# Pre-sheared relative-bias strips in DRAM with one contiguous load per strip, and a refitted DMA and transpose cost model

A Trainium2 kernel in Tile, reviewed for correctness before it was run.

## The reference

~~~python
import math
import jax, jax.numpy as jnp
from jax import lax
import numpy as np
D_MODEL = 1024
BATCH = 1
SEQ = 512
DEPTH = 1
DEC_BATCH = 8
DEC_SEQ = 1
PAST_LEN = 1024
PAGE_SIZE = 128
D_MIX = D_MODEL
D_A = D_MIX // 2
D_B = D_MIX - D_A
H_A = 4
DV_A = D_A // H_A
DK_A = DV_A // 2
GATE_RANK = 16
GATE_TEMP = 16.0
GLA_CHUNK = 64
H_B = 8
HD_B = D_B // H_B
DILATED_GROUPS = ((128, 1), (512, 4), (2048, 16))
WINDOW = 2048
ATTN_BLOCK = 128
N_BUCKETS = 32
MAX_EXACT = 16
MAX_DISTANCE = 2048
LN_EPS = 1e-5
RMS_EPS = 1e-6
DEEPNORM_ALPHA = (2.0 * DEPTH) ** 0.25
DEEPNORM_BETA = (8.0 * DEPTH) ** -0.25
SPLITS = (H_A * DK_A, H_A * DK_A, D_A, GATE_RANK, D_A, D_B, D_B, D_B, D_B)
D_IN = 256 + 256 + 512 + 16 + 512 + 512 + 512 + 512 + 512
kernel_name = "hymba_gla_dilated_swa_deepnorm_step"
F32 = jnp.float32
def layer_norm(x, g, b):
    xf = x.astype(F32)
    mu = jnp.mean(xf, axis=-1, keepdims=True)
    var = jnp.mean(jnp.square(xf - mu), axis=-1, keepdims=True)
    return ((xf - mu) * lax.rsqrt(var + LN_EPS) * g.astype(F32) + b.astype(F32)).astype(x.dtype)
def t5_bucket(dist):
    d = jnp.maximum(dist.astype(F32), 1.0)
    log_b = MAX_EXACT + jnp.log(d / MAX_EXACT) / math.log(MAX_DISTANCE / MAX_EXACT) * (N_BUCKETS - MAX_EXACT)
    log_b = jnp.minimum(log_b.astype(jnp.int32), N_BUCKETS - 1)
    return jnp.where(dist < MAX_EXACT, dist, log_b)
def gla_chunked(q, k, v, log_a, s0, chunk):
    B, T = q.shape[:2]
    n = T // chunk
    def to_chunks(a):
        return a.astype(F32).reshape(B, n, chunk, H_A, a.shape[-1]).transpose(1, 0, 3, 2, 4)
    causal = jnp.tril(jnp.ones((chunk, chunk), dtype=bool))
    def step(state, inp):
        qc, kc, vc, gc = inp
        b = jnp.cumsum(gc, axis=2)
        diff = b[:, :, :, None, :] - b[:, :, None, :, :]
        decay = jnp.exp(jnp.where(causal[None, None, :, :, None], diff, -jnp.inf))
        att = jnp.einsum('bhtd,bhsd,bhtsd->bhts', qc, kc, decay)
        o = (jnp.einsum('bhts,bhsv->bhtv', att, vc)
             + jnp.einsum('bhtd,bhdv->bhtv', qc * jnp.exp(b), state))
        b_last = b[:, :, -1:, :]
        new_state = (jnp.exp(b_last[:, :, 0, :])[..., None] * state
                     + jnp.einsum('bhsd,bhsv->bhdv', kc * jnp.exp(b_last - b), vc))
        return new_state, o
    s_final, o = lax.scan(step, s0.astype(F32), (to_chunks(q), to_chunks(k), to_chunks(v), to_chunks(log_a)))
    return o.transpose(1, 0, 3, 2, 4).reshape(B, T, H_A, DV_A), s_final
def dilated_attention(q, k_all, v_all, q_idx, rel_bias):
    L = k_all.shape[1]
    scale = HD_B ** -0.5
    qf = q.astype(F32)
    ms, ss, outs = [], [], []
    for window, dil in DILATED_GROUPS:
        dist = jnp.arange(window // dil + 1, dtype=jnp.int32) * dil
        idx = q_idx[:, None] - dist[None, :]
        valid = idx >= 0
        idx_c = jnp.clip(idx, 0, L - 1)
        kg = jnp.take(k_all, idx_c, axis=1).astype(F32)
        vg = jnp.take(v_all, idx_c, axis=1).astype(F32)
        bias = rel_bias[t5_bucket(dist)].astype(F32).T
        logits = jnp.einsum('bqhd,bqjhd->bhqj', qf, kg) * scale + bias[None, :, None, :]
        logits = jnp.where(valid[None, None], logits, -jnp.inf)
        m = jnp.max(logits, axis=-1, keepdims=True)
        p = jnp.exp(logits - m)
        s = jnp.sum(p, axis=-1, keepdims=True)
        outs.append(jnp.einsum('bhqj,bqjhd->bhqd', p, vg) / s)
        ms.append(m)
        ss.append(s)
    m_all = jnp.maximum(jnp.maximum(ms[0], ms[1]), ms[2])
    wts = [s * jnp.exp(m - m_all) for m, s in zip(ms, ss)]
    out = (wts[0] * outs[0] + wts[1] * outs[1] + wts[2] * outs[2]) / (wts[0] + wts[1] + wts[2])
    return out.transpose(0, 2, 1, 3)
def prompt_dilated(q, k, v, rel_bias):
    B, S = q.shape[:2]
    nb = S // ATTN_BLOCK
    qb = q.reshape(B, nb, ATTN_BLOCK, H_B, HD_B).transpose(1, 0, 2, 3, 4)
    def body(args):
        blk, q_blk = args
        q_idx = blk * ATTN_BLOCK + jnp.arange(ATTN_BLOCK, dtype=jnp.int32)
        return dilated_attention(q_blk, k, v, q_idx, rel_bias)
    out = lax.map(body, (jnp.arange(nb, dtype=jnp.int32), qb))
    return out.transpose(1, 0, 2, 3, 4).reshape(B, S, H_B, HD_B)
def mixer_layer(x, s0, k_past, v_past, w_in, w_alpha2, b_alpha, gla_norm_g, w_out, ln_g, ln_b, rel_bias):
    B, T, _ = x.shape
    h = jnp.einsum('btd,de->bte', x, w_in)
    split_points = [int(c) for c in np.cumsum(SPLITS)[:-1]]
    qa, ka, va, za, ga, qb, kb, vb, gb = jnp.split(h, split_points, axis=-1)
    log_a = jax.nn.log_sigmoid((jnp.einsum('btr,rk->btk', za, w_alpha2) + b_alpha).astype(F32)) / GATE_TEMP
    qa = qa.reshape(B, T, H_A, DK_A) * (DK_A ** -0.5)
    ka = ka.reshape(B, T, H_A, DK_A)
    va = va.reshape(B, T, H_A, DV_A)
    log_a = log_a.reshape(B, T, H_A, DK_A)
    chunk = GLA_CHUNK if T % GLA_CHUNK == 0 else T
    o_a, s_new = gla_chunked(qa, ka, va, log_a, s0, chunk)
    o_a = o_a * lax.rsqrt(jnp.mean(jnp.square(o_a), axis=-1, keepdims=True) + RMS_EPS) * gla_norm_g.astype(F32)
    o_a = o_a.reshape(B, T, D_A)
    qb = qb.reshape(B, T, H_B, HD_B)
    kb = kb.reshape(B, T, H_B, HD_B)
    vb = vb.reshape(B, T, H_B, HD_B)
    if k_past is None:
        o_b = prompt_dilated(qb, kb, vb, rel_bias)
        keep = min(WINDOW, T)
        k_rows, v_rows = kb[:, T - keep:], vb[:, T - keep:]
    else:
        w_past = k_past.shape[1]
        k_all = jnp.concatenate([k_past, kb], axis=1)
        v_all = jnp.concatenate([v_past, vb], axis=1)
        q_idx = w_past + jnp.arange(T, dtype=jnp.int32)
        o_b = dilated_attention(qb, k_all, v_all, q_idx, rel_bias)
        k_rows, v_rows = kb, vb
    o_b = o_b.reshape(B, T, D_B)
    mix = jnp.concatenate([o_a * jax.nn.silu(ga.astype(F32)), o_b * jax.nn.silu(gb.astype(F32))], axis=-1)
    y = jnp.einsum('bte,ed->btd', mix.astype(x.dtype), w_out)
    x_new = layer_norm(DEEPNORM_ALPHA * x + y, ln_g, ln_b)
    return x_new, s_new, k_rows, v_rows
def setup_inputs(seed: int = 0) -> dict:
    key = jax.random.key(seed)
    ks = jax.random.split(key, 14)
    w_past = min(WINDOW, PAST_LEN)
    x_prompt = jax.random.normal(ks[0], (BATCH, SEQ, D_MODEL), F32)
    x_sample = jax.random.normal(ks[1], (DEC_BATCH, DEC_SEQ, D_MODEL), F32)
    state_gla = 0.5 * jax.random.normal(ks[2], (DEPTH, DEC_BATCH, H_A, DK_A, DV_A), F32)
    cache_k_win = jax.random.normal(ks[3], (DEPTH, DEC_BATCH, w_past, H_B, HD_B), F32)
    cache_v_win = jax.random.normal(ks[4], (DEPTH, DEC_BATCH, w_past, H_B, HD_B), F32)
    col_scale = np.ones((D_IN,), np.float32)
    offs = np.cumsum((0,) + SPLITS)
    col_scale[offs[2]:offs[3]] = DEEPNORM_BETA
    col_scale[offs[7]:offs[8]] = DEEPNORM_BETA
    w_in = jax.random.normal(ks[5], (DEPTH, D_MODEL, D_IN), F32) * (D_MODEL ** -0.5) * jnp.asarray(col_scale)
    w_alpha2 = jax.random.normal(ks[6], (DEPTH, GATE_RANK, H_A * DK_A), F32) * (GATE_RANK ** -0.5)
    b_alpha = 0.1 * jax.random.normal(ks[7], (DEPTH, H_A * DK_A), F32)
    gla_norm_g = 1.0 + 0.02 * jax.random.normal(ks[8], (DEPTH, DV_A), F32)
    w_out = jax.random.normal(ks[9], (DEPTH, D_MIX, D_MODEL), F32) * (D_MIX ** -0.5) * DEEPNORM_BETA
    ln_g = 1.0 + 0.02 * jax.random.normal(ks[10], (DEPTH, D_MODEL), F32)
    ln_b = 0.02 * jax.random.normal(ks[11], (DEPTH, D_MODEL), F32)
    rel_bias = 0.5 * jax.random.normal(ks[12], (N_BUCKETS, H_B), F32)
    return {"x_prompt": x_prompt, "x_sample": x_sample, "state_gla": state_gla,
            "cache_k_win": cache_k_win, "cache_v_win": cache_v_win,
            "w_in": w_in, "w_alpha2": w_alpha2, "b_alpha": b_alpha, "gla_norm_g": gla_norm_g,
            "w_out": w_out, "ln_g": ln_g, "ln_b": ln_b, "rel_bias": rel_bias}
def reference(x_prompt, x_sample, state_gla, cache_k_win, cache_v_win, w_in, w_alpha2, b_alpha,
              gla_norm_g, w_out, ln_g, ln_b, rel_bias):
    yp, ys = x_prompt, x_sample
    sp_l, ss_l, kp_l, vp_l, ks_l, vs_l = [], [], [], [], [], []
    for l in range(DEPTH):
        params = (w_in[l], w_alpha2[l], b_alpha[l], gla_norm_g[l], w_out[l], ln_g[l], ln_b[l], rel_bias)
        s0p = jnp.zeros((yp.shape[0], H_A, DK_A, DV_A), F32)
        yp, sp, kp, vp = mixer_layer(yp, s0p, None, None, *params)
        ys, ss, kn, vn = mixer_layer(ys, state_gla[l], cache_k_win[l], cache_v_win[l], *params)
        sp_l.append(sp); ss_l.append(ss); kp_l.append(kp); vp_l.append(vp); ks_l.append(kn); vs_l.append(vn)
    state_gla_prompt = jnp.stack(sp_l)
    state_gla_sample = jnp.stack(ss_l)
    k_win_prompt = jnp.stack(kp_l)
    v_win_prompt = jnp.stack(vp_l)
    k_win_sample_new = jnp.stack(ks_l)
    v_win_sample_new = jnp.stack(vs_l)
    return (yp, ys, state_gla_prompt, state_gla_sample, k_win_prompt, v_win_prompt, k_win_sample_new, v_win_sample_new)
_drawn_inputs = setup_inputs
def setup_inputs(seed=0):
    import zlib
    import numpy as np
    out = dict(_drawn_inputs(seed))
    spreads = {}
    factors = {'cache_k_win': 3.086, 'gla_norm_g': 8.0, 'ln_g': 2.857, 'ln_b': 2.83, 'rel_bias': 5.071}
    for name, (base, spread) in spreads.items():
        noise = np.random.default_rng([zlib.crc32(name.encode()), seed]).standard_normal(out[name].shape)
        drawn = base * np.exp(spread * noise) if base else spread * noise
        out[name] = __import__('jax').numpy.asarray(drawn.astype(out[name].dtype))
    for name, factor in factors.items():
        out[name] = (out[name] * factor).astype(out[name].dtype)
    return out
~~~

## The kernel before

This version passed the check below.

Parts that the change does not touch are left out, as marked.

~~~python
import math
from collections import defaultdict
from contextlib import ExitStack
import numpy as np
import concourse.bass as bass
import concourse.tile as tile
from concourse import mybir
from concourse._compat import with_exitstack
F32 = mybir.dt.float32
F32R = mybir.dt.float32r
I32 = mybir.dt.int32
BF16 = mybir.dt.bfloat16
U8 = mybir.dt.uint8
AF = mybir.ActivationFunctionType
ALU = mybir.AluOpType
AX = mybir.AxisListType
P = 128
DM = 1024
KT = DM // P
NP = 512
NB = 8
NT = NP + NB
TW = (NP // 2 + NB, NP // 2)
TS = (slice(0, TW[0]), slice(TW[0], NT))
TT = NP // P
Q0, QN = (0, P, TW[0], TW[0] + P), (P, P + NB, P, P)
HA, HB = 4, 8
GW = 256
ALPHA = 2.0 ** 0.25
LN_EPS = 1e-5
RMS_EPS = 1e-6
LEVELS = (32, 16, 8, 4, 2, 1)
CH = 64
NC = NP // CH
NEG = -1.0e30
OFF = dict(qa=0, ka=256, va=512, za=1024, ga=1040, qb=1552, kb=2064, vb=2576, gb=3088)
D_IN = 3600
C_ID = 0
C_ONE = 128
C_BLK = 129
C_E2 = 131
C_PN = 259
C_LN = 291
C_AV = 355
C_SG = 419
C_MB = 547
C_W = 675
C_M = len(LEVELS) * 32 + CH
T_N = 512
T_P = 768
T_R = 35
T_D = T_N + 128
T_W = T_D + 258
N_WARM = 7
ROWS = 66
SLOTS = dict(
    g=23,
    w=8, r=3,
    sv=4,
    pt=2, far=5, tp=2, vp=2,
    t2=2, st=3,
    pr=4,
    t1=5, ob=3,
    m=6)
BANKS = dict(d=3, s=3, t=2)
FROM_POOL = 2500.0
TO_PE, FROM_PE, OTHER, AFTER_DMA, WITHIN = 600.0, 250.0, 150.0, 500.0, 120.0
LATE = 1000.0
SWITCH = 140
RING = 8
PIECE = 256
SPARE = 800.0
ORDER = "qa0 qb0 qb1 qb2 qb3 kb0 kb1 vb0 kb2 kb3 gb0 vb1 gb1 gb2 va0 gb3 va1 ga0 ga1 ga2 ga3".split()
class Op:
    made = 0
    def __init__(self, eng, fn, args, kw):
        self.eng, self.fn, self.args, self.kw = eng, fn, args, kw
        Op.made += 1
        aps = [x for x in args if isinstance(x, bass.AP)]
        extra = [x for x in kw.values() if isinstance(x, bass.AP)]
        self.writes, self.reads = [aps[0]], aps[1:] + [x for k, x in kw.items() if isinstance(x, bass.AP) and k != "accum_out"]
        if "accum_out" in kw:
            self.writes.append(kw["accum_out"])
        if fn == "tensor_tensor_reduce":
            self.writes.append(self.reads.pop())
        n = max(size(x) for x in aps + extra)
        psum = any(x.tensor.space == bass.MemoryType.PSUM for x in aps)
        self.mode = None
        self.port = eng.name == "POOL" or (eng.name == "DVE" and len(aps) + len(extra) > 1 and not psum and n > 64)
        if fn == "dma_start":
            c = 640 if eng.name == "SP" else 100
            x = aps[aps[0].tensor.space == bass.MemoryType.DRAM]
            run = 4 * min(run_of(x) for x in aps)
            rate = 130 if run <= 128 else 175 if x.ap[0][1] <= 64 else 340 if run >= 4096 else 230
            self.xfer = max(4 * total(x) / rate, 200)
            self.late = 600 * (rate == 175)
        elif eng.name == "PE":
            m, n, slow = size(aps[1]), size(aps[2]), aps[2].dtype == F32
            self.mode = tuple(32 if x <= 32 else 64 if x <= 64 else P for x in (aps[1].ap[0][1], m if slow and fn != "transpose" else P))
            r0 = aps[1].offset // aps[1].ap[0][0] // 32
            c0 = aps[0].offset // aps[0].ap[0][0] // 32 if self.mode[1] < P else 0
            self.cells = [(r, k) for r in range(r0, r0 + self.mode[0] // 32) for k in range(c0, c0 + self.mode[1] // 32)]
            self.gap = 17 if slow and fn != "transpose" else 5
            if fn == "transpose":
                c = 109
            else:
                c = 2 * max(n * .8333 + 2, m * .83 + 5) if slow else max(n, 64) * .4167 + 11
        elif eng.name == "DVE":
            fast = fn in ("tensor_copy", "tensor_scalar", "memset") and not psum
            ptr = fn in ("tensor_scalar", "scalar_tensor_tensor") and any(size(x) == 1 for x in aps[1:]) and n > 1
            c = ((n / 2 if fast else n) + (155 if fn == "transpose" else 124 if ptr else 66)) / .96
        elif eng.name == "ACT":
            c = n / 1.2 + (52 if psum else 97) + 90 * (len(extra) + (fn == "mul" and len(aps) > 2))
        else:
            c = n * .87 if fn == "memset" else n * 2.15 + 100
        self.cost = c
def run_of(x):
    n = 1
    for step, c in reversed(x.ap[1:]):
        if step != n:
            break
        n *= c
    return n
def size(x):
    return math.prod(c for _, c in x.ap[1:])
def total(x):
    return math.prod(c for _, c in x.ap)
class Engine:
    def __init__(self, name, eng):
        self.name, self.eng, self.free = name, eng, 0.0
        self.port_from = self.port_to = self.last = 0.0
        self.mode, self.cells = None, {}
    def __getattr__(self, fn):
        return lambda *args, **kw: Op(self, fn, args, kw)
class Need:
    def __init__(self, tag, name, shape, dt=F32, spare=0):
        self.tags, self.name, self.shape, self.dt, self.spare = (tag,) if isinstance(tag, str) else tag, name, shape, dt, spare
class Pair:
    def __init__(self, *needs):
        self.needs = needs
class Batch(list):
    eng, mode, cells, port, gap = (property(lambda self, n=n: getattr(self[0], n)) for n in ("eng", "mode", "cells", "port", "gap"))
    cost = property(lambda self: sum(x.cost for x in self))
class At:
    def __init__(self, name, n=1):
        self.name, self.n = name, n
class Task:
    def __init__(self, gen, prio, seq):
        self.gen, self.prio, self.seq = gen, prio, seq
        self.item = self.heads = None
        self.done = False
class Plan:
    def __init__(self, nc):
        self.engines = {n: Engine(n, e) for n, e in (("PE", nc.tensor), ("DVE", nc.vector), ("ACT", nc.scalar),
                                                     ("POOL", nc.gpsimd), ("SP", nc.sync))}
        self.dma = 0.0
# ... lines 157 to 167 left out
    def share(self, x, n):
        self.shares[x.tensor.name] = n
    def free(self, *xs):
        for x in xs:
            name = x.tensor.name
            self.shares[name] = self.shares.get(name, 1) - 1
            if self.shares[name] == 0:
                last = {}
                for (_, eng), end in self.uses.pop(name, {}).items():
                    last[eng] = max(last.get(eng, 0.0), end)
                tag, (pool, t, _) = self.slot_of.pop(name)
                self.slots[tag].append((pool, t, last))
    def alloc(self, need):
        for i, tag in enumerate(need.tags):
            slots = self.slots[tag]
            if len(slots) > (need.spare if i == len(need.tags) - 1 else 0):
                s = min(slots, key=lambda s: max(s[2].values(), default=0.0))
                slots.remove(s)
                pool, t, last = s
                x = pool.tile(need.shape, need.dt, name=need.name, tag=t)
                self.slot_of[x.tensor.name] = (tag, s)
                whole = (True, 0, P, 0, 1 << 30)
                self.uses[x.tensor.name] = {(whole, e): end for e, end in last.items()}
                return x
        return None
    @staticmethod
    def region(x, write):
        if x.tensor.space == bass.MemoryType.DRAM:
            return (write, 0, 1, 0, 1)
        step, n = x.ap[0]
        b = 1 if x.dtype == U8 else 2 if x.dtype == BF16 else 4
        pitch = math.prod(x.tensor.shape[1:])
        k = step // pitch if b == 4 and step % pitch == 0 else 1
        p, f = divmod(x.offset, step // k)
        return (write, p, p + (n - 1) * k + 1, f * b, (f + 1 + sum((c - 1) * s for s, c in x.ap[1:])) * b)
    def ready(self, op):
        t = 0.0
        for write, aps in ((False, op.reads), (True, op.writes)):
            for x in aps:
                _, p0, p1, f0, f1 = self.region(x, write)
                bank = x.tensor.space == bass.MemoryType.PSUM
                for ((w, q0, q1, g0, g1), e), end in self.uses[x.tensor.name].items():
                    same = e == op.eng.name
                    if w and write and x.tensor.space == bass.MemoryType.DRAM:
                        continue
                    if not same and bank or (w if same else w or write) and p0 < q1 and q0 < p1 and f0 < g1 and g0 < f1:
                        if same:
                            lat = WITHIN if e in ("DVE", "ACT") else 0.0
                        else:
                            lat = AFTER_DMA if e == "SP" else FROM_POOL if e == "POOL" else TO_PE if op.eng.name == "PE" else FROM_PE if e == "PE" else OTHER
                        t = max(t, end + lat)
        return t
    def advance(self, t):
# ... lines 221 to 223 left out
        while True:
# ... lines 225 to 243 left out
            if isinstance(t.item, Batch):
                t.heads, t.item = [(t.item, max(self.ready(op) for op in t.item))], None
                return True
            if isinstance(t.item, (Op, tuple)):
# ... lines 248 to 250 left out
                return True
    def run(self):
        while self.tasks:
            best = None
            for t in sorted(self.tasks, key=lambda t: (t.prio, t.seq)):
                if not self.advance(t):
                    continue
                for op, ready in t.heads:
                    start = self.begin(op, ready)
                    if op.mode and t.prio < 100:
                        start = max(start, ready + SPARE)
                    key = (start, t.prio, t.seq)
                    if best is None or key < best[0]:
# ... lines 264 to 269 left out
            t = best[1]
            op, ready = min(t.heads, key=lambda h: self.begin(*h) + h[0].cost)
            t.heads = None
            for op in op if isinstance(op, Batch) else (op,):
                self.issue(op, self.begin(op, ready))
    def begin(self, op, ready):
        eng = op.eng
        if op.mode:
            if op.mode == eng.mode:
                return max(ready, eng.last + op.gap, *(eng.cells.get(x, 0.0) for x in op.cells))
            return max(ready, eng.free)
        start = max(eng.free, ready, self.ring[0] if op.fn == "dma_start" else 0.0)
        if op.port:
            other = self.engines["DVE" if eng.name == "POOL" else "POOL"]
# ... lines 284 to 286 left out
    def issue(self, op, start):
        eng = op.eng
        end = start + op.cost
        if op.mode:
            if op.mode != eng.mode:
                end += max(0.0, eng.free + SWITCH - start)
                eng.mode, eng.cells = op.mode, {}
            eng.last = start
            eng.cells.update((x, end) for x in op.cells)
        eng.free = max(eng.free, end)
        if op.port:
            eng.port_from, eng.port_to = start, end
        unit = "SP" if op.fn == "dma_start" else eng.name
        if unit == "SP":
            end = 300 + LATE * (self.dma > start + 1300) + op.late
            self.dma = max(self.dma, start + 1300) + op.xfer * (1.0 if start < 2700 else .8 if start < 9000 else 1)
            end += self.dma
            self.ring = self.ring[1:] + [end]
        for write, aps in ((False, op.reads), (True, op.writes)):
            for x in aps:
                self.uses[x.tensor.name][self.region(x, write), unit] = end
        getattr(eng.eng, op.fn)(*op.args, **op.kw)
        self.issued += 1
@with_exitstack
def trunk(ctx: ExitStack, tc: tile.TileContext, xT, xp, xs, state, ck, cv, w_in, wab, gnorm,
# ... lines 312 to 314 left out
    PS = bass.MemoryType.PSUM
    Op.made = 0
    plan = Plan(nc)
    T, V, S, G, D = (plan.engines[n] for n in ("PE", "DVE", "ACT", "POOL", "SP"))
    const = ctx.enter_context(tc.tile_pool(name="const", bufs=1))
    buf = ctx.enter_context(tc.tile_pool(name="buf", bufs=1))
    acc = ctx.enter_context(tc.tile_pool(name="acc", bufs=1, space=PS))
    dram = ctx.enter_context(tc.tile_pool(name="dram", bufs=1, space=bass.MemoryType.DRAM))
# ... lines 323 to 329 left out
    def cst(name, shape, dt=F32):
        return const.tile(shape, dt, name=name)
    def rsqrt(o, x, scale, eps, between=None):
        n = size(x)
        t = yield Need("m", "newton", [P, 2 * n])
        t, half = t[:x.ap[0][1], :n], t[:x.ap[0][1], n:]
        if between:
            yield S.activation(o, x, AF.Ln, scale=scale, bias=ln_eps)
# ... lines 338 to 356 left out
        yield V.tensor_tensor(lo, raw, hi.bitcast(F32), op=ALU.subtract)
    cf = cst("cf", [P, C_E2])
    ident = cf[:, C_ID:C_ID + P]
    one = cf[:, C_ONE:C_ONE + 1]
    blk = cf[:, C_BLK:C_BLK + 2]
    cm_w = cst("cm", [P, C_M // 4], I32)
    cm = cm_w.bitcast(U8)[:, :len(LEVELS) * 32].rearrange("p (l t) -> p l t", t=32)
    cm_d = cm_w.bitcast(U8)[:, len(LEVELS) * 32:]
    gn = cst("gn", [P, 1])
    keep = cst("keep", [P, P])
    same = cst("same", [P, P])
    rb_w = cst("rb", [ROWS, ROWS], F32R)
    rb = rb_w[:, :64].rearrange("p (b h) -> p b h", b=NB)
    ka_s, qa_s = cst("ka_s", [P, 2, NB]), cst("qa_s", [P, 2, NB])
    la_s = cst("la_s", [P, 2, NB])
    dg = cst("dg", [P, TT * HA])
    el = cst("el", [P, 2, NC])
    ssq, rmss = cst("ssq", [P, TT * HA]), cst("rmss", [P, TT * HA])
    q_s, k_s = cst("q_s", [P, 4, NB]), cst("k_s", [P, 4, NB])
    q_rows = cst("q_rows", [32, P])
    vnt, vat = cst("vnt", [P, 4, NB]), cst("vat", [P, 4, NB])
    lt_w = cst("lt", [P, 130])
    lt = lt_w[:, :P].rearrange("p (k r) -> p k r", k=2)
    sums_s, pn_r = cst("sums_s", [ROWS, 2]), cst("pn_r", [ROWS, 32])
    o_pv, o_bs, o_as = cst("o_pv", [P, 4, NB]), vnt, cst("o_as", [P, NB * HA])
    yts = lt[:, 0, :].rearrange("p (m b) -> p m b", b=NB)
    ga_s, gb_s = cst("ga_s", [P, 4, NB]), cst("gb_s", [P, 4, NB])
    tabr = dram.tile([HB, T_R, T_P], F32, name="tabr")
    vad = dram.tile([NB, 512], F32, name="vad")
    qsd = dram.tile([NB, 512], F32, name="qsd")
    psd_s = dram.tile([64, 256], F32, name="psd_s")
    B = {}
    def make(key, need, n=1):
        B[key] = yield need
        if n > 1:
            plan.share(B[key], n)
        mark(key)
    class Group:
        def __init__(self, src, c0, name, width):
            self.src, self.c0, self.name, self.w = src, c0, name, width
            self.more = 2 if name == "wo0_" else 0
            self.parts = width // P
            self.kk = KT // self.parts
            self.n = KT if width == P else 512 // width
            self.hi, self.lo, self.tiles = [], [], []
        def at(self, k):
            return At(self.name, k // self.n + 1)
        def load(self, i):
            raw = yield Need("r", f"raw{i}_{self.name}", [P, self.kk, self.w])
            k = (i * self.kk + KT // 2 * (self.src is w_out)) % KT
            rows = self.src[k * P:(k + self.kk) * P, self.c0:self.c0 + self.w]
            yield D.dma_start(raw, rows.rearrange("(k p) n -> p k n", p=P))
            raws.append((self, i, raw))
            mark("raw")
        def part(self, name):
            tags = ("w",)
            if self.src is w_out:
                tags += ("sv",) * (plan.marks["sample"] == 2) + ("pt",) * (plan.marks["ob1"] == 4) + ("g",)
            return (yield Need(tags, name + self.name, [P, self.kk, self.w + self.more], F32R, spare=tags[-1] == "g"))
        def split(self, i, raw):
# ... lines 417 to 425 left out
            if self.more:
                s, e = wsum[:, i * self.kk:(i + 1) * self.kk], slice(self.w, self.w + self.more)
                yield V.tensor_reduce(s, raw[:, :, :GW], axis=AX.X, op=ALU.add)
                s = s[:, :, None].to_broadcast([P, self.kk, self.more])
                yield V.tensor_copy(a[:, :, e], s)
                yield V.tensor_tensor(b[:, :, e], s, a[:, :, e].bitcast(F32), op=ALU.subtract)
# ... lines 432 to 463 left out
    FIRST = (("x", 0, TS[0]), ("w", 0, 1), ("x", 0, TS[1]), ("w", 1, 2), ("x", 1, TS[0]), ("x", 1, TS[1]),
             ("w", 2, 3), ("x", 2), ("w", 3, 4), ("x", 3), ("w", 4, 6), ("x", 4), ("x", 5), ("w", 6, 8), ("x", 6), ("x", 7))
    ka_raw = []
    def first_loads():
        za = w_in[:, OFF["za"]:OFF["za"] + 16].rearrange("(k p) n -> p k n", p=P)
        for n, a, *b in FIRST:
# ... lines 470 to 474 left out
            else:
# ... lines 476 to 480 left out
                if a == 0:
                    nc.scalar.preload_act_table_set("natural_log_exp_and_others")
            mark("first")
        yield D.dma_start(zw[:, :, 14:30], za)
        yield D.dma_start(wz, wab[None, 66:].to_broadcast([4, 32, 256]))
        mark("zw")
        yield D.dma_start(cf, c_f[:, :C_E2])
        add(weight_loads(), 14.7)
        B["rb_raw"] = yield Need("t1", "rb_raw", [64, NB, HB])
        for i in range(2):
            yield D.dma_start(B["rb_raw"][i * 32:i * 32 + 32], rel_bias[:, None, :].to_broadcast([32, NB, HB]))
        yield D.dma_start(cm_w, c_m)
        mark("const")
# ... lines 494 to 496 left out
    def first_splits():
        late = None
        for j, (n, a, *b) in enumerate(FIRST):
            yield At("first", max(j + 1, 2))
            if n == "x":
                c = b[0] if b else slice(0, NT)
# ... lines 503 to 509 left out
                else:
                    yield from split(xraw[a // 2][:, a % 2, c], xh[a][:, c], xl[a][:, c])
                    mark("xs")
                    if late:
                        yield late[0](*late[1:], op=ALU.subtract)
                        late = None
                        free(ka_raw[0])
                        mark("kas")
            else:
# ... lines 519 to 536 left out
                elif a == 1:
                    yield V.tensor_copy(hi, raw)
                    late = V.tensor_tensor, lo, raw, hi.bitcast(F32)
                    continue
                else:
# ... lines 542 to 612 left out
    def by_tile(x, n=4):
        return bass.AP(tensor=x.tensor, offset=x.offset, ap=[[P, n], [n * P, NB], [1, P]])
    def into(key, own, m, scale):
        def evac(ps, u):
# ... lines 617 to 652 left out
    def dense():
# ... lines 654 to 657 left out
        pk = {}
        first = ("ka0", "ka1", "qa1")
        for u in range(2):
            for n in first:
                pk[n, u] = yield bank(("d", "s"), f"ps_{n}{u}")
        by_part = [(n, i) for i in range(3) for n in ("qa1", "ka0", "ka1")]
# ... lines 664 to 681 left out
        yield from make("qa", Need("g", "qa", [P, 2, NP]), 2)
        for n in first:
            for u in range(2):
                add((into("ka", ka_s, int(n[2]), 1.0) if n[0] == "k" else into("qa", qa_s, 1, 0.125))(pk[n, u], u), 2)
# ... lines 686 to 701 left out
    def gate_decay(pz):
# ... lines 703 to 714 left out
                             start=m == 0, stop=m == 1, skip_group_check=True) for m in range(2) for j in range(TT))
        free(zT, wz)
        zv = [x[:, :2 * QN[1]].rearrange("p (m t) -> p m t", m=2) for x in zp]
        lv, bv = (x[:, :2 * NP].rearrange("p (m t) -> p m t", m=2) for x in (la, b))
        ls = la[:, 2 * NP:].rearrange("p (m b) -> p m b", m=2)
        parts_ = [(zv[j][:, :, :P], lv[:, :, j * P:j * P + P], lv[:, :, j * P:j * P + P]) for j in range(TT)]
        parts_.append((zv[1][:, :, P:], ls, la_s))
        for j in (0, 1, 4, 2, 3):
            z, o, to = parts_[j]
            if j == 1:
                yield S.activation(ls, parts_[4][0], AF.Abs)
            if j != 4:
                yield S.activation(o, z, AF.Abs)
            yield S.activation(o, o, AF.Exp, scale=-1.0)
            yield S.activation(o, o, AF.Ln, bias=1.0)
            yield V.scalar_tensor_tensor(to, z, 0.0, o, op0=ALU.min, op1=ALU.subtract)
            if j == 4:
                mark("la_s")
                continue
            if j != 1:
                free(zp[j])
            for m in range(2):
                yield V.tensor_tensor_scan(bv[:, m, j * P:j * P + P], keep, lv[:, m, j * P:j * P + P], 0.0, ALU.mult, ALU.add)
        free(zp[1], la)
        mark("b")
    def bias_table():
        yield At("const")
        tab = dram.tile([HB, T_P], F32, name="tab")
        raw = yield Need("g", "ct_raw", [66, T_D])
        yield D.dma_start(raw, c_t[:, :T_D])
        ct = yield Need("g", "ct", [66, T_D], F32R)
        yield V.tensor_copy(ct, raw)
        free(raw)
        tsb = yield Need("g", "tsb", [HB, T_P])
        yield V.memset(tsb[:, T_N:T_P - P], NEG)
        yield At("rb")
        for c, to in ((slice(0, T_N), slice(0, T_N)), (slice(T_N, T_D), slice(T_P - P, T_P))):
            pt = yield bank("t", "ps_tab")
            yield T.matmul(pt[:HB, :c.stop - c.start], rb[:, 0, :], ct[:, c], start=True, stop=True)
            yield copy(tsb[:, to], pt[:HB, :c.stop - c.start])
            free(pt)
        yield D.dma_start(tab, tsb)
        free(ct, tsb)
        yield D.dma_start(tabr, tab[:, None, :].to_broadcast([HB, T_R, T_P]))
        mark("tab")
    def gla_levels():
        yield At("b")
        for n in ("ks0", "ks1"):
            yield At("zero_" + n)
        b, qa, ka = B["b"], B["qa"], B["ka"]
        B["qs"] = yield Need("g", "qs", [P, 2, 2, NP // 2])
        made = []
        for li, h in enumerate(LEVELS):
            W = NP // (2 * h)
            bv = b.rearrange("p (w x) -> p w x", x=2 * h)
            d = yield Need("g", f"d{h}", [P, 2 * NP])
            dv = d.rearrange("p (m w u h) -> p m w u h", m=2, u=2, h=h)
            if h > 1:
                yield V.tensor_tensor(d.rearrange("p (w x) -> p w x", x=2 * h), bv,
                                      bv[:, :, h - 1:h].to_broadcast([P, 2 * W, 2 * h]), op=ALU.subtract)
            else:
                bm = b.rearrange("p (m w u h) -> p m w u h", m=2, u=2, h=h)
                yield V.tensor_tensor(dv[:, :, :, 1, :], bm[:, :, :, 1, :], bm[:, :, :, 0, :], op=ALU.subtract)
            yield S.activation(dv[:, :, :, 1, :], dv[:, :, :, 1, :], AF.Exp, scale=1.0 / 16)
            if h > 1:
                yield S.activation(dv[:, :, :, 0, :], dv[:, :, :, 0, :], AF.Exp, scale=-1.0 / 16)
            yield At("ka_done", 4)
            yield At("qa_done", 4)
            yield At("level", li // 2)
            qv = qa.rearrange("p m (w u h) -> p m w u h", u=2, h=h)
            kv = ka.rearrange("p m (w u h) -> p m w u h", u=2, h=h)
# ... lines 786 to 802 left out
    def gla_level(made):
# ... lines 804 to 812 left out
        for h2 in range(2):
            for i, (li, h, _, _) in enumerate(made):
                x = ps[h2][:, i * 8 * w:(i + 1) * 8 * w].rearrange("p (c w) -> p c w", w=w)
                o = B["near"][:, h2].rearrange("p c (w u h) -> p c w u h", u=2, h=h)[:, :, :, 1, :]
                mk = cm[:, li, :].rearrange("p (w h) -> p w h", h=h)[:, None].to_broadcast([P, 8, 32 // h, h])
                yield V.copy_predicated(o, mk, x.rearrange("p c (w h) -> p c w h", h=h))
                mark("level_done")
            free(ps[h2])
    def gla_diagonal():
# ... lines 822 to 838 left out
        for h2 in range(2):
            yield V.tensor_tensor(B["near"][:, h2], eye[:, None, :].to_broadcast([P, 8, CH]),
                                  dg.rearrange("p (c u) -> p c u", u=2)[:, :, h2:h2 + 1].to_broadcast([P, 8, CH]), op=ALU.mult)
        free(eye)
        mark("dg")
    def gla_state():
# ... lines 845 to 851 left out
        for c in (slice(0, NC), slice(NC, 2 * NC)):
            yield V.tensor_tensor(kdw[:, c], bw[:, c, CH - 1:CH].to_broadcast([P, NC, CH]), bw[:, c], op=ALU.subtract)
        yield S.activation(kd, kd, AF.Exp, scale=1.0 / 16)
        for m in range(2):
# ... lines 856 to 1027 left out
            yield copy(B[f"v{i}"][:, t, :], ps)
            free(ps)
            mark(f"vb{i}")
        return evac_f, evac
    def values_turn(g):
        yield At(f"vb{g}", 4)
        vp = yield Need("vp", f"vp{g}", [P, 2, GW])
        B[f"vp{g}"] = vp
        x = B[f"v{g}"]
        step = x.ap[0][0]
        for r in range(4):
            yield D.dma_start(vp[r * 32:r * 32 + 32], bass.AP(tensor=x.tensor, offset=x.offset + r * step, ap=[[4 * step, 32], [GW, 2], [1, GW]]))
            mark(f"vp{g}")
        free(x)
    def values_store(g):
        yield At(f"vb{g}", 4)
        yield D.dma_start(vw_p[:, g * GW:g * GW + GW].rearrange("(t p) c -> p t c", p=P), B[f"v{g}"])
        free(B[f"v{g}"])
    def strips():
        yield At("tab")
        yield At("qb", 1)
        for h0, pi in ((0, 0), (0, 1), (4, 0), (4, 1)):
            for h in range(h0, h0 + 4):
                yield At(f"kb{h // 2}{pi}")
                strip = yield Need("st", f"strip{h}{pi}", [P, 256 + 64 * pi])
                plan.share(strip, 2)
                B["strip", h, pi] = strip
                row = tabr[h]
                yield D.dma_start(strip[:, 64 * pi:], bass.AP(tensor=row.tensor, offset=row.offset + T_N - P - 1, ap=[[T_P - 1, 4], [T_P - 4, 32], [1, 256]]))
                if pi:
                    yield D.dma_start(strip[:, :64], bass.AP(tensor=row.tensor, offset=row.offset + T_P - P + 31, ap=[[0, 4], [T_P - 1, 32], [1, 64]]))
                mark(f"strip{h}{pi}")
    def scores(m, pi):
        qt = (2 * pi, 2 * pi + 1)
        for v in range(2):
            yield At(f"strip{2 * m + v}{pi}")
        yield At(f"qb{m}{pi}")
        for u in range(pi + 1):
            yield At(f"kb{m}{u}")
        every = [(v, q) for v in range(2) for q in (qt if pi else qt[:1])]
        pr = yield Pair(*(Need("pr", f"pr{2 * m + v}{q}", [P, 256 + 32 * (q - 1) if pi else 384]) for v, q in every))
        ps = yield Pair(*(bank(("s", "d"), f"ps_s{2 * m + v}{q}") for v, q in every))
        pr, ps = ({(v, q): z[every.index((v, q if pi else qt[0]))] for v in range(2) for q in qt} for z in (pr, ps))
        kp, qx, qk = B[f"kp{m}"], [B[f"q{x}{m // 2}"] for x in "hl"], B[f"qk{m // 2}"]
        far = [32 * max(q - 1, 0) for q in range(TT)]
        cols = {q: slice(P, 384) if q == 1 else slice(0, P if q == 0 else 256 + far[q]) for q in qt}
        yield Batch(T.matmul(ps[v, q][:, cols[q].start + far[q]:cols[q].stop], qx[a][v * 64:v * 64 + 64, m % 2, q * P:q * P + P],
                             kp[v * 64:v * 64 + 64, b, max(q - 1, 0) * P:(q + 1) * P], start=i == 0 and q != 1, stop=i == 2, skip_group_check=True)
                    for q in qt for i, (a, b) in enumerate(((0, 0), (0, 1), (1, 0))) for v in range(2))
        if pi:
            yield Batch(T.matmul(ps[v, q][r * 32:r * 32 + 32, :far[q]], qk[v * 64:v * 64 + 64, 0, m % 2, (q - 2) * P + r * 32:(q - 2) * P + r * 32 + 32],
                                 qk[v * 64:v * 64 + 64, 1, m % 2, r:(q - 1) * P:4],
                                 start=False, stop=True, skip_group_check=True) for q in qt for v in range(2) for r in range(4))
            free(qk)
        free(kp, *qx)
        for v in range(2):
            if not pi:
                plan.share(ps[v, qt[0]], 2)
# ... lines 1086 to 1088 left out
    def softmax(h, q, ps_all, pr_all, cols):
        ps, pr = ps_all[:, cols], pr_all[:, cols]
        pi, j = q // 2, q % 2
        n, far = cols.stop - cols.start, 32 * max(q - 1, 0)
        strip = B["strip", h, pi]
        ms = yield Need("m", f"ms{h}{q}", [P, 2])
        mx, sums = ms[:, 0:1], ms[:, 1:2]
        yield V.tensor_tensor_reduce(pr, ps, strip[:, 256 + 64 * pi - n:], -1.0, 3.0e38, ALU.add, ALU.min, mx)
        free(ps_all, strip)
        yield S.activation(pr, pr, AF.Exp, bias=mx, scale=-1.0, accum_out=sums)
        yield V.reciprocal(sums, sums)
# ... lines 1100 to 1105 left out
        if far:
# ... lines 1107 to 1114 left out
            if far == 32:
                yield V.tensor_tensor(to.rearrange("p (r i) -> p r i", i=32), x[:, None, :].to_broadcast([P, 4, 32]),
                                      same.rearrange("p (r i) -> p r i", i=32), op=ALU.mult)
            else:
                yield V.tensor_tensor(to.rearrange("p (k r i) -> p k r i", r=4, i=32),
                                      x.rearrange("p (k i) -> p k i", i=32)[:, :, None, :].to_broadcast([P, 2, 4, 32]),
                                      same.rearrange("p (r i) -> p r i", i=32)[:, None].to_broadcast([P, 2, 4, 32]), op=ALU.mult)
            free(tp)
        pt = yield bank("t", f"ps_pt{h}{q}")
# ... lines 1124 to 1131 left out
    def weighted(g, pi):
# ... lines 1133 to 1142 left out
        pts = [B[f"pt{h // 2}{pi}"][:, h % 2] for h in hs]
        soon, both, late = (0, P), (0, 256), (P, 256)
        if pi:
            far = [B[f"far{h}"] for h in hs]
            parts_ = [(vp, 0, far, 0, both), (vp, 1, far, 256, late), (v, 1, pts, 0, soon), (v, 2, pts, P, both), (v, 3, pts, 384, late)]
        else:
            parts_ = [(v, 0, pts, 0, both), (v, 1, pts, 256, late)]
        yield Batch(T.matmul(pv[h % 2 * 64:h % 2 * 64 + 64, h // 2 * GW + c0:h // 2 * GW + c1], x[:, k, h * 64:h * 64 + 64],
                             p[h][:, c:c + c1 - c0], start=n == 0 and h < 2, stop=n == len(parts_) - 1, skip_group_check=True)
# ... lines 1152 to 1162 left out
    def sample_queries():
# ... lines 1164 to 1166 left out
        for bi in range(NB):
            past = yield Need("sv", f"past{bi}", [P, 2, 512])
            yield D.dma_start(past, ck[bi])
            qbc = yield Need("t2", f"qbc{bi}", [P, 512])
            yield D.dma_start(qbc, qsd[bi:bi + 1, :].to_broadcast([P, 512]))
            add(sample_logit(bi, past, qbc), 17.8)
    def sample_logit(bi, past, qbc):
# ... lines 1174 to 1182 left out
    def sample_softmax():
# ... lines 1184 to 1198 left out
        free(prod)
        yield V.tensor_tensor(l32[:32, :64].rearrange("p (r u) -> p r u", u=2), ln_new[:, None, :].to_broadcast([32, 32, 2]),
                              m32.rearrange("p (r u) -> p r u", u=2), op=ALU.mult)
        raw = yield Need("t1", "cts_raw", [66, T_W - T_D])
# ... lines 1203 to 1214 left out
        mx_s, sum_s = cst("mx_s", [64, 1]), cst("sum_s", [64, 1])
        yield V.tensor_reduce(mx_s, sl_, axis=AX.X, op=ALU.max, negate=True)
        p_s = yield Need("t2", "p_s", [64, 257])
        yield S.activation(p_s, sl_, AF.Exp, bias=mx_s, accum_out=sum_s)
# ... lines 1219 to 1235 left out
    def sample_values():
        yield At("psd_s")
        for bi in range(NB):
            vv = yield Need("sv", f"vv{bi}", [P, 2, 512])
            yield D.dma_start(vv, cv[bi])
            pb = yield Need("sv", f"pb{bi}", [P, 4, 256])
            row = psd_s[bi * 8:bi * 8 + 8, :]
            for h2 in range(2):
                yield D.dma_start(pb[h2 * 64:h2 * 64 + 64],
                                  bass.AP(tensor=row.tensor, offset=row.offset + h2 * 256, ap=[[0, 64], [512, 4], [1, 256]]))
            add(sample_value(bi, vv, pb), 10.8)
        mark("sv_free")
# ... lines 1248 to 1258 left out
    def sample_past():
# ... lines 1260 to 1275 left out
        yield V.memset(qx, 0.0)
        qx_d = bass.AP(tensor=qx.tensor, offset=qx.offset, ap=[qx.ap[0], [130, NB // 2], [64, 2], [32, 2], [1, 2]])
        for m in range(2):
            yield V.tensor_tensor(qx_d[:, :, :, m], qd[:, m, :].rearrange("p (c d) -> p c d", d=2)[:, :, :, None].to_broadcast([P, NB // 2, 2, 2]),
                                  blk[:, None, None, :].to_broadcast([P, NB // 2, 2, 2]), op=ALU.mult)
        free(tmp)
        s4s = []
# ... lines 1283 to 1293 left out
    def sample_state():
        yield At("vat_out")
        for i in range(2):
# ... lines 1297 to 1300 left out
            for h2 in range(2):
                yield D.dma_start(v4[h2 * 64:h2 * 64 + 64],
                                  bass.AP(tensor=vad.tensor, offset=vad.offset + 4 * i * 512 + h2 * P,
                                          ap=[[0, 64], [512, 4], [256, 2], [1, P]]))
            for bb in range(4):
                bi = i * 4 + bb
# ... lines 1307 to 1419 left out
    def ln_rows():
        yield At("y0_done", 1)
        for n, src in (("gamma", ln_g), ("beta", ln_b)):
            B[n] = yield Need("g", n, [P, DM])
            yield D.dma_start(B[n], src.to_broadcast([P, DM]))
            mark("ln")
    def residual(t):
# ... lines 1427 to 1684 left out
_OUTS = [((512, 1024), (1, 512, 1024)), ((8, 1024), (8, 1, 1024)), ((256, 128), (1, 1, 4, 64, 128)),
         ((2048, 128), (1, 8, 4, 64, 128)), ((512, 512), (1, 1, 512, 8, 64)), ((512, 512), (1, 1, 512, 8, 64)),
         ((8, 512), (1, 8, 1, 8, 64)), ((8, 512), (1, 8, 1, 8, 64))]
def kernel(x_prompt, x_sample, state_gla, cache_k_win, cache_v_win, w_in, w_alpha2, b_alpha, gla_norm_g,
# ... lines 1689 to 1693 left out
    A = np.asarray
# ... lines 1695 to 1714 left out
    for name, a in ins.items():
        a = np.ascontiguousarray(a)
        arrays[f"in_{name}_dram"] = a
        args.append(nc.dram_tensor(f"in_{name}_dram", a.shape, _mybir.dt.from_np(a.dtype), kind="ExternalInput").ap())
    for i, (shape, _) in enumerate(_OUTS):
        args.append(nc.dram_tensor(f"out_{i}_dram", shape, F32, kind="ExternalOutput").ap())
# ... lines 1721 to 1725 left out
~~~

## The change

The bias strips for prompt attention used to be read diagonally from 35 replicas of the table row, with one or two DMAs per strip. This version shears the table once in DRAM. Four copies of the near table at pitch `T_R` and four copies of the far table feed `tabx`, which holds every head's strip in its final [128, 320] layout, so each strip becomes one plain load with long contiguous rows. The planner's DMA cost now follows run length and the number of engines that the outer dimension allows, and the cost of a VectorE transpose is lowered.

~~~diff
--- before.py
+++ after.py
@@ -47,9 +47,10 @@
 C_W = 675
 C_M = len(LEVELS) * 32 + CH
 T_N = 512
 T_P = 768
-T_R = 35
+T_R = T_P + 4
+T_S = 320
 T_D = T_N + 128
 T_W = T_D + 258
 N_WARM = 7
 ROWS = 66
@@ -90,11 +91,12 @@
         if fn == "dma_start":
             c = 640 if eng.name == "SP" else 100
             x = aps[aps[0].tensor.space == bass.MemoryType.DRAM]
             run = 4 * min(run_of(x) for x in aps)
-            rate = 130 if run <= 128 else 175 if x.ap[0][1] <= 64 else 340 if run >= 4096 else 230
-            self.xfer = max(4 * total(x) / rate, 200)
-            self.late = 600 * (rate == 175)
+            run = min(run, 4096)
+            k = max(j for j in range(1, 17) if all(outer(x) % j == 0 for x in aps))
+            self.xfer = 4 * total(x) / run * max(13, 8.4 + .0368 * run) / k
+            self.late = 0
         elif eng.name == "PE":
             m, n, slow = size(aps[1]), size(aps[2]), aps[2].dtype == F32
             self.mode = tuple(32 if x <= 32 else 64 if x <= 64 else P for x in (aps[1].ap[0][1], m if slow and fn != "transpose" else P))
             r0 = aps[1].offset // aps[1].ap[0][0] // 32
@@ -107,9 +109,9 @@
                 c = 2 * max(n * .8333 + 2, m * .83 + 5) if slow else max(n, 64) * .4167 + 11
         elif eng.name == "DVE":
             fast = fn in ("tensor_copy", "tensor_scalar", "memset") and not psum
             ptr = fn in ("tensor_scalar", "scalar_tensor_tensor") and any(size(x) == 1 for x in aps[1:]) and n > 1
-            c = ((n / 2 if fast else n) + (155 if fn == "transpose" else 124 if ptr else 66)) / .96
+            c = ((n / 2 if fast else n) + (92 if fn == "transpose" else 124 if ptr else 66)) / .96
         elif eng.name == "ACT":
             c = n / 1.2 + (52 if psum else 97) + 90 * (len(extra) + (fn == "mul" and len(aps) > 2))
         else:
             c = n * .87 if fn == "memset" else n * 2.15 + 100
@@ -120,8 +122,10 @@
         if step != n:
             break
         n *= c
     return n
+def outer(x):
+    return next((c for _, c in x.ap if c != 1), 1)
 def size(x):
     return math.prod(c for _, c in x.ap[1:])
 def total(x):
     return math.prod(c for _, c in x.ap)
@@ -380,9 +384,9 @@
     sums_s, pn_r = cst("sums_s", [ROWS, 2]), cst("pn_r", [ROWS, 32])
     o_pv, o_bs, o_as = cst("o_pv", [P, 4, NB]), vnt, cst("o_as", [P, NB * HA])
     yts = lt[:, 0, :].rearrange("p (m b) -> p m b", b=NB)
     ga_s, gb_s = cst("ga_s", [P, 4, NB]), cst("gb_s", [P, 4, NB])
-    tabr = dram.tile([HB, T_R, T_P], F32, name="tabr")
+    tabx = dram.tile([HB, P, T_S], F32, name="tabx")
     vad = dram.tile([NB, 512], F32, name="vad")
     qsd = dram.tile([NB, 512], F32, name="qsd")
     psd_s = dram.tile([64, 256], F32, name="psd_s")
     B = {}
@@ -738,9 +742,10 @@
         free(zp[1], la)
         mark("b")
     def bias_table():
         yield At("const")
-        tab = dram.tile([HB, T_P], F32, name="tab")
+        tab = dram.tile([HB, 4 * (T_R - 1)], F32, name="tab")
+        tabf = dram.tile([HB, 4, P], F32, name="tabf")
         raw = yield Need("g", "ct_raw", [66, T_D])
         yield D.dma_start(raw, c_t[:, :T_D])
         ct = yield Need("g", "ct", [66, T_D], F32R)
         yield V.tensor_copy(ct, raw)
@@ -752,11 +757,15 @@
             pt = yield bank("t", "ps_tab")
             yield T.matmul(pt[:HB, :c.stop - c.start], rb[:, 0, :], ct[:, c], start=True, stop=True)
             yield copy(tsb[:, to], pt[:HB, :c.stop - c.start])
             free(pt)
-        yield D.dma_start(tab, tsb)
+        yield D.dma_start(bass.AP(tensor=tab.tensor, offset=tab.offset, ap=[[4 * (T_R - 1), HB], [T_R, 4], [1, T_N]]),
+                          tsb[:, None, :T_N].to_broadcast([HB, 4, T_N]))
+        yield D.dma_start(tabf, tsb[:, None, T_P - P:].to_broadcast([HB, 4, P]))
         free(ct, tsb)
-        yield D.dma_start(tabr, tab[:, None, :].to_broadcast([HB, T_R, T_P]))
+        for src, first, row, step, c, n in ((tab, T_N - P - 1, T_R - 1, -4, T_S - 256, 256), (tabf, 31, P, -1, 0, T_S - 256)):
+            yield D.dma_start(bass.AP(tensor=tabx.tensor, offset=tabx.offset + c, ap=[[32 * T_S, 4 * HB], [T_S, 32], [1, n]]),
+                              bass.AP(tensor=src.tensor, offset=src.offset + first, ap=[[row, 4 * HB], [step, 32], [1, n]]))
         mark("tab")
     def gla_levels():
         yield At("b")
         for n in ("ks0", "ks1"):
@@ -1051,12 +1060,9 @@
                 yield At(f"kb{h // 2}{pi}")
                 strip = yield Need("st", f"strip{h}{pi}", [P, 256 + 64 * pi])
                 plan.share(strip, 2)
                 B["strip", h, pi] = strip
-                row = tabr[h]
-                yield D.dma_start(strip[:, 64 * pi:], bass.AP(tensor=row.tensor, offset=row.offset + T_N - P - 1, ap=[[T_P - 1, 4], [T_P - 4, 32], [1, 256]]))
-                if pi:
-                    yield D.dma_start(strip[:, :64], bass.AP(tensor=row.tensor, offset=row.offset + T_P - P + 31, ap=[[0, 4], [T_P - 1, 32], [1, 64]]))
+                yield D.dma_start(strip, tabx[h][:, T_S - 256 - 64 * pi:])
                 mark(f"strip{h}{pi}")
     def scores(m, pi):
         qt = (2 * pi, 2 * pi + 1)
         for v in range(2):
~~~

## The check

The check is the build for the chip, then a run in the instruction-level simulator with its race detector on. The run must end, and the outputs must be finite and agree with the reference within bounds. The ways it can end:

A. it passes
B. a data race: two accesses to the same memory (SBUF, PSUM or DRAM) that nothing orders, a PSUM bank conflict among them
C. a semaphore race: a wait that different increments can meet, or an increment or clear that is not ordered with a wait and can change what the wait sees
D. deadlock or hang: instructions wait on each other for ever, whether the build finds the cycle, the simulator stops, or the run times out
E. NaN or inf turns up in an output or on the way
F. wrong values: finite, but they differ from the reference by more than the check allows
G. a read of memory that was never written or still holds another tile's data, or an access out of bounds
H. the build refuses the kernel: no space, an operand or instruction that the hardware rules do not allow, or a check of the builder such as low-precision accumulation
I. the chip stops the program with an error

## The review, before the run

**Near-table indices.** The old read was `offset + T_N - P - 1` with steps `[T_P - 1, 4], [T_P - 4, 32], [1, 256]`. Modulo 768 that is column 383 - r - 4i + c.

The new read of `tab` uses first 383, outer step `T_R - 1` = 771 over 32 (h, r) pairs, step -4 over i, and 256 columns. Since 4·771 = 3084 is the row pitch of `tab`, pair (h, r) lands at 3084h + 771r. Relative to copy r at 772r, the column is again 383 - r - 4i + c, so the shear is right. Columns range from 256 to 638. The largest index within a row is 2316 + 638 = 2954, below 3084, so the read stays in bounds.

**Near-table contents: least trust.** `tsb` has three parts:
- 0..511 is the near bias.
- 512..639 is NEG, from `V.memset(tsb[:, T_N:T_P - P], NEG)`.
- 640..767 is the far table.

The old code stored all 768 columns with `D.dma_start(tab, tsb)`. The new store is `ap=[[4 * (T_R - 1), HB], [T_R, 4], [1, T_N]]` from `tsb[:, None, :T_N]`, which writes only columns 0..511 of each copy. The next copy starts at 772, so columns 512..771 of every copy have no writer.

The shear reads up to column 638. With t = 4i + r, column 383 - t + c reaches 512 once c ≥ 129 + t. That leaves 127 - t unwritten elements for query t, or 8128 per head.

These elements are the causal mask. Distance is 511 - column, so columns from 512 up are future keys that must receive NEG. They do reach the softmax. For q = 0, n is 128 and the operand is `strip[:, 256 + 64 * pi - n:]`, which is c = 128..255. Row t = 0 then takes 127 unwritten words. No other DMA writes `tab`, and the memset of NEG now feeds nothing that is stored.

Never-written DRAM holds NaN in the simulator. The NaN passes through `tabx` into `strip`, then into `tensor_tensor_reduce`, `mx`, `Exp` and the prompt output. If that memory happened to be finite, the causal mask would be missing instead.

**Far table.** The old column was 640 + 31 - i + c. `tabf` holds columns 640..767 four times, and the read is (4h + r)·128 + 31 - i + c with c < 64, so indices 0..94. This matches and is fully written.

**`tabx` layout.** The write is [[32·320, 32], [320, 32], [1, n]], giving row h·128 + r·32 + i. Near columns go to 64..319 and far columns to 0..63. The load `tabx[h][:, T_S - 256 - 64 * pi:]` takes 64.. for pi = 0 and 0.. for pi = 1, which matches the strip widths 256 and 320.

**Ordering.** The chain `tsb` → `tab`/`tabf` → `tabx` → `strip` goes through DRAM tiles that Tile tracks, and the reads overlap the writes. `mark("tab")` still precedes the strips. `free(ct, tsb)` comes after both stores are issued, and Tile orders the reuse of those slots. The two `tabx` writes touch disjoint columns.

**Operands.** Both sides of each new DMA have three dims and a contiguous last dim. The source may repeat through its zero step. The destinations name each element once. The -4 and -1 steps never go below their base.

**Cost model.** `outer` and the new `k` mirror the Trainium skill's rule in "DMA: Bandwidth & Descriptors": the largest divisor up to 16 common to both slowest dims. j = 1 always qualifies, so `max` is never empty. Costs reorder the plan and choose engines and slots within it. A changed order could exhaust slots at build, but the number of `st` strips and their shares are unchanged.

**Which class.** The root is a read of unwritten DRAM. The tile as a whole has been written, so the likely symptom is NaN, either on the way or in the output. A message naming the uninitialised read itself is the close alternative.

Chances: A 3%, B 1%, C 1%, D 2%, E 51%, F 5%, G 33%, H 3%, I 1%.

Forecast: E.

## The result

The version produced NaN or inf.

~~~text
NonfiniteError: tab_287 has 65024 nan elements, 24.8046875%
~~~

## The repair

A later version passed the same check. Against the failing version:

~~~diff
--- before.py
+++ after.py
@@ -42,19 +42,20 @@
 C_PN = 259
 C_LN = 291
 C_AV = 355
 C_SG = 419
 C_MB = 547
 C_W = 675
 C_M = len(LEVELS) * 32 + CH
 T_N = 512
 T_P = 768
-T_R = T_P + 4
+T_M = T_P - P
+T_R = T_M + 4
 T_S = 320
 T_D = T_N + 128
 T_W = T_D + 258
 N_WARM = 7
 ROWS = 66
 SLOTS = dict(
     g=23,
     w=8, r=3,
     sv=4,
@@ -752,21 +753,21 @@
         free(raw)
         tsb = yield Need("g", "tsb", [HB, T_P])
         yield V.memset(tsb[:, T_N:T_P - P], NEG)
         yield At("rb")
         for c, to in ((slice(0, T_N), slice(0, T_N)), (slice(T_N, T_D), slice(T_P - P, T_P))):
             pt = yield bank("t", "ps_tab")
             yield T.matmul(pt[:HB, :c.stop - c.start], rb[:, 0, :], ct[:, c], start=True, stop=True)
             yield copy(tsb[:, to], pt[:HB, :c.stop - c.start])
             free(pt)
-        yield D.dma_start(bass.AP(tensor=tab.tensor, offset=tab.offset, ap=[[4 * (T_R - 1), HB], [T_R, 4], [1, T_N]]),
-                          tsb[:, None, :T_N].to_broadcast([HB, 4, T_N]))
-        yield D.dma_start(tabf, tsb[:, None, T_P - P:].to_broadcast([HB, 4, P]))
+        yield D.dma_start(bass.AP(tensor=tab.tensor, offset=tab.offset, ap=[[4 * (T_R - 1), HB], [T_R, 4], [1, T_M]]),
+                          tsb[:, None, :T_M].to_broadcast([HB, 4, T_M]))
+        yield D.dma_start(tabf, tsb[:, None, T_M:].to_broadcast([HB, 4, P]))
         free(ct, tsb)
         for src, first, row, step, c, n in ((tab, T_N - P - 1, T_R - 1, -4, T_S - 256, 256), (tabf, 31, P, -1, 0, T_S - 256)):
             yield D.dma_start(bass.AP(tensor=tabx.tensor, offset=tabx.offset + c, ap=[[32 * T_S, 4 * HB], [T_S, 32], [1, n]]),
                               bass.AP(tensor=src.tensor, offset=src.offset + first, ap=[[row, 4 * HB], [step, 32], [1, n]]))
         mark("tab")
     def gla_levels():
         yield At("b")
         for n in ("ks0", "ks1"):
             yield At("zero_" + n)
~~~

## Which parts matter

Each of these was run through the same check:

- only the part of the repair at lines 51 to 51 (from `T_R = T_P + 4`) of the failing version: produced NaN or inf, as before

## Why

The fault is the width of the store that fills `tab`. Before the change, `D.dma_start(tab, tsb)` put all 768 columns of `tsb` in DRAM. Columns 0 to 511 are the near bias, 512 to 639 are `NEG` from `V.memset(tsb[:, T_N:T_P - P], NEG)`, and 640 to 767 are the far table.

The new store has destination `ap=[[4 * (T_R - 1), HB], [T_R, 4], [1, T_N]]` and source `tsb[:, None, :T_N]`. It writes columns 0 to 511 of each copy and nothing more. With `T_R` at 772, columns 512 to 771 of each copy have no writer, except that the last copy's row ends at column 767. The far columns go to `tabf`, so the `NEG` columns are stored nowhere.

The near shear then reads beyond what was stored. Its tuple is `(tab, T_N - P - 1, T_R - 1, -4, T_S - 256, 256)`. For query t = 4i + r and column c, it reads column 383 - t + c of copy r. That runs from 256 up to 638.

Columns from 512 up are reached when c ≥ 129 + t, which is 127 - t elements for query t. Summed over 128 queries this is 8128 per head, and over eight heads 65024.

The tool reports `65024 nan elements, 24.8046875%`. The near DMA reads 32 × 32 × 256 = 262144 elements, and 65024 of 262144 is 24.8046875%. Count, share and the name `tab_287` agree with that one read. The message therefore belongs to the source of the near shear, ahead of `tabx`, the strips and the softmax.

The repair introduces `T_M = T_P - P`, which is 640, and stores `[1, T_M]` from `tsb[:, None, :T_M]`. The `NEG` columns 512 to 639 now reach DRAM, and the highest column read, 638, is among those written. This is a cure: the causal mask is back in the strips, and no check has been loosened.

The other repaired lines do not remove the fault:
- `T_R = T_M + 4` packs the copies more tightly. Four pitches of 643 make 2572, and the last copy ends at 3·644 + 640 = 2572, so the layout fits exactly. The run with only this part still produced NaN, as the arithmetic says, because columns 512 and up of each copy stayed unwritten.
- `tsb[:, None, T_M:]` replaces `tsb[:, None, T_P - P:]`. Both start at 640, so this is a change of name.

The store width with the old pitch of 772 was not run. By arithmetic it should suffice, since copies of 640 columns fit at pitch 772, and the read still tops out at column 638.

The cost-model lines (`outer`, `k`, the transpose cost of 92) do not change what any DMA reads or writes, and the repair leaves them alone.

## On a chip

It would do harm: the strip elements for future keys would come from DRAM bytes that the kernel never wrote, so the causal mask would be lost or replaced by leftover data, and the prompt attention would be wrong or not finite unless those bytes happened to mask the same keys. This rests on the code's indices; what an unwritten DRAM tile holds on the chip is not shown.

## The review in hindsight

The forecast was right. The deciding step compared the store's width with the reach of the shear: "columns 512..771 of every copy have no writer" against "Columns range from 256 to 638". It then counted 127 - t elements per query and 8128 per head. Eight heads give the tool's 65024 exactly.

The choice between E and G was argued from the words "The tile as a whole has been written". The stores in fact cover `tab` only in part; the run ended as E, but does not show that this argument is the reason. The review let the NaN travel through `tabx`, `strip` and `Exp`. The check actually stopped at the first read of `tab`, which the words "on the way" cover.

There are small slips in harmless places. The last copy's row ends at column 767, not 771, and the strip load has two dims on each side, not three. "The largest index within a row is 2316 + 638 = 2954" pairs the last copy with the first copy's top column. With r = 3 the top column is 635, so the index is 2951. The bound still holds.

## What to carry to other kernels

When a table is re-laid in DRAM and then read diagonally, work out the lowest and highest column that the read reaches and compare them with the columns that the store writes. The pitch or the allocated width does not answer that question. Padding and mask values are data: if a fill such as `NEG` is written on chip, find the DMA that carries it to every reader. Counting the uncovered elements per row gives a number that a tool's NaN count can confirm.
